# A change to a kernel

A Trainium2 kernel in Tile for eight cores. Each change is traced through the code before it is run; then its result is given, and at the end why.

## The inputs

From the reference program:

~~~python
D_MODEL = 1024
BATCH = 1
SEQ = 512
DEPTH = 1
HEAD_DIM = 64
RWKV_HEADS = 8
RWKV_WIDTH = RWKV_HEADS * HEAD_DIM
ATT_Q_HEADS = 8
ATT_KV_HEADS = 2
ATT_GROUP = ATT_Q_HEADS // ATT_KV_HEADS
ATT_WIDTH = ATT_Q_HEADS * HEAD_DIM
KV_WIDTH = ATT_KV_HEADS * HEAD_DIM
WINDOW = 128
BLOCK = 128
DECAY_LORA = 32
ICLR_LORA = 32
GATE_LORA = 96
D_FF = 2816
N_BRANCH = 2
RMS_EPS = 1e-6
GN_EPS = 64e-5
RWKV_COLS = 3 * RWKV_WIDTH + DECAY_LORA + ICLR_LORA + GATE_LORA
ATT_COLS = ATT_WIDTH + 2 * KV_WIDTH
GATE_COLS = N_BRANCH * D_MODEL
IN_COLS = RWKV_COLS + ATT_COLS + GATE_COLS
kernel_name = "rwkv7_swa_sink_macaron_hybrid"
_first_inputs = setup_float32
_narrow_inputs = setup_float32
~~~

The reference program's inputs, by name, type and shape, before any split over the cores:

~~~text
x: bfloat16 [1, 512, 1024]
ffn1_norm: bfloat16 [1, 1024]
ffn1_w_gate: bfloat16 [1, 1024, 2816]
ffn1_w_up: bfloat16 [1, 1024, 2816]
ffn1_w_down: bfloat16 [1, 2816, 1024]
mix_norm: bfloat16 [1, 1024]
w_in: bfloat16 [1, 1024, 4512]
rwkv_mu: bfloat16 [1, 1696]
rwkv_w0: bfloat16 [1, 512]
rwkv_w_lora_up: bfloat16 [1, 32, 512]
rwkv_a0: bfloat16 [1, 512]
rwkv_a_lora_up: bfloat16 [1, 32, 512]
rwkv_g_lora_up: bfloat16 [1, 96, 512]
rwkv_k_k: bfloat16 [1, 512]
rwkv_k_a: bfloat16 [1, 512]
rwkv_r_k: bfloat16 [1, 8, 64]
rwkv_ln_w: bfloat16 [1, 512]
rwkv_ln_b: bfloat16 [1, 512]
attn_q_norm: bfloat16 [1, 64]
attn_k_norm: bfloat16 [1, 64]
attn_sinks: bfloat16 [1, 8]
w_branch_rwkv: bfloat16 [1, 512, 1024]
w_branch_attn: bfloat16 [1, 512, 1024]
w_out: bfloat16 [1, 1024, 1024]
ffn2_norm: bfloat16 [1, 1024]
ffn2_w_gate: bfloat16 [1, 1024, 2816]
ffn2_w_up: bfloat16 [1, 1024, 2816]
ffn2_w_down: bfloat16 [1, 2816, 1024]
final_norm: bfloat16 [1, 1024]
~~~

## The kernel

This version passes the check below. Parts that the changes do not touch are left out, as marked.

~~~python
import contextlib
from concourse import mybir, bass
RG = [list(range(8))]
BF = mybir.dt.bfloat16
F32 = mybir.dt.float32
U16 = mybir.dt.uint16
ACT = mybir.ActivationFunctionType
OP = mybir.AluOpType
AX = mybir.AxisListType
EXP_SET = "exp_and_others"
D, T, FF, NW = 1024, 512, 352, 800
MT = [(0, 128), (128, 128), (256, 96)]
def input_shard_spec():
    s = ("core_a", "core_b", "hbm")
    spec = {}
    for f in ("ffn1", "ffn2"):
        spec[f + "_w_gate"] = (None, None, s)
        spec[f + "_w_up"] = (None, None, s)
        spec[f + "_w_down"] = (None, s, None)
    for n in ("rwkv_w0", "rwkv_a0", "rwkv_k_k", "rwkv_k_a", "rwkv_ln_w", "rwkv_ln_b", "attn_sinks"):
        spec[n] = (None, s)
    spec["rwkv_r_k"] = (None, s, None)
# ... lines 23 to 25 left out
def kernel(tc, ins, outs):
    nc = tc.nc
    mm = nc.tensor.matmul
    act = nc.scalar.activation
    V, G = nc.vector, nc.gpsimd
    with tc.sbuf_pool(name="sb", bufs=1) as sb, tc.sbuf_pool(name="tmp", bufs=2) as tp, tc.psum_pool(
        name="psb", bufs=6
    ) as ppb, tc.psum_pool(name="psa", bufs=2) as ppa:
        def bank(name, dt=F32, tag="b"):
            pool = ppb if tag == "b" else ppa
            return pool.tile([128, 512] if dt == F32 else [128, 1024], dt, name=name, tag=tag)
        def late(inst, after):
            tc.add_manual_dep(
                inst.ins, after.ins.name,
                mybir.DependencyInfo(mybir.DependencyClass.Sync, mybir.DependencyReason.DATA), reason="late",
            )
        def const_mask(name, shape, dt, steps):
            t = sb.tile(shape, dt, name=name)
            G.memset(t[:], 1.0)
            for pat, cop, base, cm in steps:
                G.affine_select(
                    out=t[:], in_=t[:], pattern=pat, compare_op=cop, fill=0.0, base=base, channel_multiplier=cm
                )
            return t
        ident = const_mask("ident", [128, 128], BF, [([[-1, 128]], OP.is_equal, 0, 1)])
        ones = sb.tile([128, 128], BF, name="ones")
        V.memset(ones[:], 1.0)
        onew = sb.tile([128, 512], BF, name="onew", tag="f2a")
        V.memset(onew[:], 1.0)
        onef = sb.tile([128, 128], F32, name="onef")
        V.memset(onef[:], 1.0)
        dcol = sb.tile([128, 1], BF, name="dcol")
        V.memset(dcol[:], 1.0 / D)
        mhalf = sb.tile([128, 8], F32, name="mhalf")
        V.memset(mhalf[:], -0.5)
        identf = sb.tile([128, 128], F32, name="identf")
        V.tensor_copy(identf[:], ident[:])
        pid = nc.sync.partition_id()
        xt = [sb.tile([128, D], BF, name=f"x{i}", tag=f"x{i}") for i in range(4)]
# ... lines 65 to 67 left out
        def load_ffn(f, after=None):
            ds = []
            for nm in ("gate", "up"):
                t = sb.tile([128, 8, FF], BF, name=f"{f}{nm}", tag=f"w{nm}")
# ... lines 72 to 75 left out
            t = sb.tile([128, 3, D], BF, name=f"{f}down", tag="wdown")
# ... lines 77 to 82 left out
        rows = sb.tile([32, 128], BF, name="rows")
# ... lines 84 to 92 left out
        xo = sb.tile([64, D], BF, name="xo")
        nc.sync.dma_start(xo[:], ins["x"][0, bass.ds(pid * 64, 64), :])
        win = sb.tile([128, 8, NW], BF, name="win")
# ... lines 96 to 99 left out
        brow = sb.tile([1, 768], BF, name="brow")
# ... lines 101 to 110 left out
        wza = sb.tile([65, 128], BF, name="wza")
# ... lines 112 to 116 left out
        wgl = sb.tile([96, 64], BF, name="wgl")
# ... lines 118 to 126 left out
        frow = sb.tile([1, D], BF, name="frow")
        nc.sync.dma_start(frow[:], ins["final_norm"][0:1, :])
        up_i = const_mask("up_i", [128, 128], BF, [([[1, 128]], OP.is_ge, 0, -1)])
# ... lines 130 to 134 left out
        amask = sb.tile([128, 256], F32, name="amask")
        G.memset(amask[:], 0.0)
        G.affine_select(out=amask[:], in_=amask[:], pattern=[[1, 256]], compare_op=OP.is_gt, fill=-1e30, base=0, channel_multiplier=-1)
        G.affine_select(out=amask[:], in_=amask[:], pattern=[[-1, 256]], compare_op=OP.is_ge, fill=-1e30, base=128, channel_multiplier=1)
        sel = sb.tile([128, 4, 64], BF, name="sel")
        G.memset(sel[:], 0.0)
        pw_out = {}
        for n in ("LakT", "AT0", "A0", "MrbT", "MrkT"):
            pw_out[n] = sb.tile([128, 4, 128], BF, name=n)
            G.memset(pw_out[n][:], 0.0)
        def bc(ap, n=4):
            return ap.unsqueeze(1).to_broadcast([ap.shape[0], n, ap.shape[1]])
        E_ = mybir.EngineType
        order = tc.manual_schedule(engines={E_.PE, E_.Activation, E_.DVE, E_.Pool})
        order.__enter__()
        selb = sb.tile([128, 16], F32, name="selb")
# ... lines 151 to 153 left out
        pairm = sb.tile([128, 2, 64], F32, name="pairm")
        for h in range(2):
            V.tensor_tensor(pairm[:, h, :], identf[:, 0:64], identf[:, 64:128], OP.add)
        def warm(src, n):
            wu = bank("wu", tag="a")
            for _ in range(n):
                n_ = src.shape[-1]
                mm(wu[:, 0:n_], lhsT=ident[:], rhs=src, start=True, stop=True, skip_group_check=True)
# ... lines 162 to 164 left out
        cols = sb.tile([128, 32], F32, name="cols")
# ... lines 166 to 169 left out
        ss1 = sb.tile([128, 4], F32, name="ss1")
        xps = [bank(f"xps{k}", BF) for k in range(4)]
        for i in range(4):
            junk = tp.tile([128, D], BF, name="junk", tag="j2")
# ... lines 174 to 180 left out
        rs1 = sb.tile([128, 4], F32, name="rs1")
        V.tensor_scalar(ss1[:], ss1[:], 1.0 / D, 1e-6, OP.mult, OP.add)
        G.tensor_tensor(rs1[:], ss1[:], mhalf[:, 0:4], OP.pow)
        xn = [sb.tile([128, 4, T], BF, name=f"xn{h}", tag=f"xe{h}") for h in range(2)]
# ... lines 185 to 190 left out
        rb1 = sb.tile([128, T], F32, name="rb1")
        def make_rb1():
            dg1 = sb.tile([128, 4, 128], F32, name="dg1", tag="f2a")
            prb = bank("prb", tag="a")
            for i in range(4):
                V.tensor_scalar(dg1[:, i, :], identf[:], rs1[:, i : i + 1], None, OP.mult)
                mm(prb[:, i * 128 : i * 128 + 128], lhsT=onef[:], rhs=dg1[:, i, :], start=(i == 0), stop=(i == 3))
            act(rb1[:], prb[:], ACT.Copy)
        hs_last = [None]
        def ffn(f, rhs, rb, recv, cc, first=None, khalf=False):
            ps_, hs, sgs = {}, [], []
            for mi in range(3):
                ps_["gate", mi] = bank(f"pgate{mi}")
            for ks in (range(4), range(4, 8)) if khalf else ():
                for mi, (m0, mn) in enumerate(MT):
                    for k in ks:
                        mm(
                            ps_["gate", mi][0:mn, :], lhsT=w[f + "gate"][:, k, m0 : m0 + mn], rhs=rhs(k),
                            start=(k == 0), stop=(k == 7),
                        )
            for nm in ("gate", "up"):
                for mi, (m0, mn) in enumerate(MT):
                    if nm == "up":
                        ps_[nm, mi] = bank(f"p{nm}{mi}")
                    p = ps_[nm, mi]
                    if nm == "up" or not khalf:
                        for k in range(8):
                            mm(p[0:mn, :], lhsT=w[f + nm][:, k, m0 : m0 + mn], rhs=rhs(k), start=(k == 0), stop=(k == 7))
                    if first is not None:
                        first()
                        first = None
                    if nm == "gate":
                        tg = sb.tile([128, T], F32, name="tg", tag=f"ft{mi}")
                        V.tensor_tensor(tg[0:mn, :], p[0:mn, :], rb[0:mn, :], OP.mult)
                        act(tg[0:mn, :], tg[0:mn, :], ACT.Silu)
                        V.scalar_tensor_tensor(tg[0:mn, :], tg[0:mn, :], 0.5, rb[0:mn, :], OP.mult, OP.mult)
                        sgs.append(tg)
                    else:
                        h = sb.tile([128, T], BF, name=f"ffh{mi}")
                        V.tensor_tensor(
                            h[0:mn, :].rearrange("p (i s q) -> p s i q", i=4, s=8),
                            sgs[mi][0:mn, :].rearrange("p (s i q) -> p s i q", i=4, s=8),
                            p[0:mn, :].rearrange("p (s i q) -> p s i q", i=4, s=8), OP.mult,
                        )
                        hs.append(h)
                        hs_last[0] = hs[0]
            for q in range(4):
                part = sb.tile([128, 4, 256], BF, name=f"part{q}")
                for a in range(2):
                    pd = bank("pd", tag="ab"[a])
                    for ii in range(2):
                        i = 2 * a + ii
                        for mi, (m0, mn) in enumerate(MT):
                            mm(
                                pd[:, ii * 256 : ii * 256 + 256], lhsT=hs[mi][0:mn, i * 128 : i * 128 + 128],
                                rhs=w[f + "down"][0:mn, mi, q * 256 : q * 256 + 256], start=(mi == 0), stop=(mi == 2),
                            )
                    dst = part[:, 2 * a : 2 * a + 2, :].rearrange("p i d -> p (i d)")
                    if a == 0:
                        V.tensor_copy(dst, pd[:])
                    else:
                        act(dst, pd[:], ACT.Copy)
                inc = cc.remote_dma_broadcast_einops(
                    recv[q][:].rearrange("p i d -> p (i d)"), part[:].rearrange("p i d -> p (i d)"),
                    remote_sem=cc.sems[q], rearrange="R (S q) F -> S (R q) F",
                )
                cc.wait_inc(cc.sems[q], inc, acquire=[recv[q][:]])
        def new_recv(n):
            return [sb.tile([128, 4, 256], BF, name=f"recv{n}{q}", tag=f"recv{q}") for q in range(4)]
        def new_every(n):
            return (
                [sb.tile([128, T, 4], BF, name=f"ev{n}{h}", tag=f"ev{h}" if n == 1 else f"xe{h}") for h in range(2)],
                sb.tile([128, 8, 64], F32, name=f"rbn{n}"),
            )
        recv = new_recv(1)
        ev1, rbm = new_every(1)
        c1s = contextlib.ExitStack()
        c1 = c1s.enter_context(
            tc.collective(replica_groups=RG, shared_outs=[t[:] for t in (*recv, *ev1, rbm)], sems=7)
        )
        ffn("ffn1", lambda k: xn[k // 4][:, k % 4, :], rb1, recv, c1, make_rb1)
# ... lines 272 to 274 left out
        icol = sb.tile([128, 2], F32, name="icol")
        V.tensor_scalar(icol[:], cols[:, 24:26], -1.0, 1.0, OP.mult, OP.add)
        nc.scalar.preload_act_table_set(EXP_SET)
        ps1 = [bank(f"ps1{h}") for h in range(2)]
# ... lines 279 to 284 left out
        def send_half(cc, s0, ps, half, gcol, ev, sq):
            pv = ps[half][:, 0:256].rearrange("p (k t) -> p k t", k=4)
            hb = sb.tile([128, 64, 4], BF, name=f"hb{half}")
            V.tensor_tensor(
                hb[:].rearrange("p t k -> p k t"), pv,
                cols[:, gcol + half * 4 : gcol + half * 4 + 4].unsqueeze(2).to_broadcast([128, 4, 64]), OP.mult,
            )
            inc = cc.remote_dma_broadcast_einops(
                ev[half][:].rearrange("p (r t) k -> p r (t k)", r=8), hb[:].rearrange("p t k -> p (t k)"),
                remote_sem=cc.sems[s0 + half], repeat="R p f -> S p R f",
            )
            cc.wait_inc(cc.sems[s0 + half], inc, acquire=[ev[half][:]])
            hb_last[0] = hb
            act(sq[:, half * 4 : half * 4 + 4, :], pv, ACT.Square)
        def send_rstd(cc, s0, sq, rb, mid):
            pm = bank("pm", tag="a")
            for k in range(8):
                mm(pm[0:64, 0:1], lhsT=sq[:, k, :], rhs=dcol[:], start=(k == 0), stop=(k == 7))
            rs = sb.tile([64, 1], F32, name="rs")
            V.tensor_scalar(rs[:], pm[0:64, 0:1], 1e-6, None, OP.add)
            G.tensor_tensor(rs[:], rs[:], mhalf[0:64, 0:1], OP.pow)
            dg = sb.tile([64, 64], F32, name="dg")
            V.tensor_scalar(dg[:], identf[0:64, 0:64], rs[:], None, OP.mult)
            pr_ = bank("prb2", tag="a")
            mm(pr_[:, 0:64], lhsT=onef[0:64, :], rhs=dg[:], start=True, stop=True)
            mid()
            rl = sb.tile([128, 64], F32, name="rl")
            V.tensor_copy(rl[:], pr_[:, 0:64])
            inc = cc.remote_dma_broadcast_einops(
                rb[:], rl[:], remote_sem=cc.sems[s0 + 2], repeat="R p f -> S p R f"
            )
            cc.wait_inc(cc.sems[s0 + 2], inc, acquire=[rb[:]])
        pb1 = bank("pb1", tag="b")
        mm(pb1[:], lhsT=ones[0:1, :], rhs=brow[:, 0:512], start=True, stop=True)
        bcv = sb.tile([128, 512], BF, name="bcv")
# ... lines 320 to 322 left out
        bcl = sb.tile([128, 129], F32, name="bcl")
        act(bcl[:], pb2[:, 0:129], ACT.Copy)
        snk8 = sb.tile([128, 1], F32, name="snk8")
        V.tensor_scalar(snk8[:], bcl[:, 128:129], 8.0, None, OP.mult)
        MU, KK, KA, RK, QN, KN = (bcv[:, a:b] for a, b in ((0, 192), (192, 256), (256, 320), (320, 384), (384, 448), (448, 512)))
        fnb = sb.tile([128, 512], BF, name="fnb")
        pb3 = bank("pb3", tag="b")
        for hh in range(2):
# ... lines 331 to 333 left out
            )
        act(fnb[:], pb3[:], ACT.Copy)
        qkn = sb.tile([64, 1], F32, name="qkn")
        V.tensor_tensor(qkn[:], cols[0:64, 26:27], cols[0:64, 27:28], OP.mult)
        x1f = sb.tile([128, 512], F32, name="x1f")
        sq1 = sb.tile([128, 8, 64], BF, name="sq", tag="sq")
        def sum_shard(q):
            for e in range(2):
                o = ps1[q // 2][:, (2 * q + e) % 4 * 64 : (2 * q + e) % 4 * 64 + 64]
                for i in range(4):
                    mm(o, lhsT=recv[q][:, i, e * 128 : e * 128 + 128], rhs=sel[:, i, :], start=False, stop=True, skip_group_check=True)
        def htok(k, i):
            return ev1[k // 4][:, i * 128 : i * 128 + 128, k % 4]
        def hall(k):
            return ev1[k // 4][:, :, k % 4]
        def t4(name, dt=BF):
            return sb.tile([128, 4, 64], dt, name=name)
        def b4(ap):
            return ap.unsqueeze(2).to_broadcast([128, 4, 64])
        def flat(t):
            return t[:].rearrange("p a b -> p (a b)")
        def gate_mm(p, j, ks):
            for k in ks:
                mm(p[:], lhsT=win[:, k, 544 + j * 128 : 672 + j * 128], rhs=hall(k), start=(k == 0), stop=(k == 7))
        def pl1_mm(ks):
            for k in ks:
                mm(pl1[0:64, :], lhsT=win[:, k, 192:256], rhs=hall(k), start=(k == 0), stop=(k == 7))
        def prk_mm(j, ks):
            for ii in range(2):
                for k in ks:
                    mm(
                        prk[j][:, ii * 192 : ii * 192 + 192], lhsT=htok(k, 2 * j + ii), rhs=win[:, k, 0:192],
                        start=(k == 0 and ii == 0), stop=True, skip_group_check=True,
                    )
        shp1 = sb.tile([64, T + 1], F32, name="shp1")
        lt = sb.tile([65, T], BF, name="lt")
# ... lines 370 to 375 left out
        sum_shard(3)
        send_half(c1, 4, ps1, 1, 8, ev1, sq1)
        pl1 = bank("pl1")
        prk = [bank(f"prk{j}") for j in range(2)]
        def first_half():
            pl1_mm(range(4))
            prk_mm(0, range(4))
            prk_mm(1, range(4))
        send_rstd(c1, 4, sq1, rbm, first_half)
        c1s.close()
        for h in range(2):
            act(x1f[:, h * 256 : h * 256 + 256], ps1[h][:, 0:256], ACT.Copy)
        gsrc = sb.tile([128, 8, 2, 64], BF, name="gsrc", tag="frow")
        gall = sb.tile([128, 8, 2, 64], BF, name="gall")
        yAll = sb.tile([128, 8, 64], BF, name="yAll")
        yRll = sb.tile([64, 8, 64], BF, name="yRll")
# ... lines 392 to 397 left out
        )
        def a2a(n, dst, src):
            inc = cy.remote_dma_broadcast_einops(dst, src, remote_sem=cy.sems[n], rearrange="R P S F -> S P R F")
            cy.wait_inc(cy.sems[n], inc, acquire=[dst])
        rbf = rbm[:].rearrange("p r t -> p (r t)")
        rt = sb.tile([128, 4], F32, name="rt")
        sho1 = sb.tile([64, T], F32, name="sho1", tag="x0")
        pm_ = sb.tile([128, 4, 192], BF, name="pmu", tag="brow")
        rkv = sb.tile([128, 4, 192], F32, name="rkv")
        def prk_src(i):
            return prk[i // 2][:, (i % 2) * 192 : (i % 2) * 192 + 192]
        pl1_mm(range(4, 8))
        prk_mm(0, range(4, 8))
# ... lines 411 to 424 left out
        pqk = [None, None]
        def qk_mm(j):
            pqk[j] = bank(f"pqk{j}", tag="a")
            for ii in range(2):
                for k in range(8):
                    mm(
                        pqk[j][:, ii * 192 : ii * 192 + 192], lhsT=htok(k, 2 * j + ii), rhs=win[:, k, 352:544],
                        start=(k == 0), stop=(k == 7),
                    )
        qk_mm(0)
# ... lines 435 to 446 left out
        th = sb.tile([128, 4, 128], F32, name="th", tag="f2a")
# ... lines 448 to 451 left out
        CW = -0.5 * 0.6065306597126334
        V.tensor_scalar(lw[:], th[:, :, 0:64], 1.0, CW, OP.add, OP.mult)
        aa = t4("aa", F32)
# ... lines 455 to 462 left out
        qk_mm(1)
# ... lines 464 to 467 left out
        r_, k_, v_ = rkv[:, :, 0:64], rkv[:, :, 64:128], rkv[:, :, 128:192]
        kkr = t4("kkr", F32)
        V.tensor_tensor(kkr[:], k_, bc(KK), OP.mult)
        E2 = sb.tile([128, 2, 4, 64], BF, name="E2")
# ... lines 472 to 477 left out
        kss = sb.tile([128, 4], F32, name="kss")
# ... lines 479 to 483 left out
        kin = sb.tile([128, 4], F32, name="kin")
        TR1 = sb.tile([128, 4, 128], BF, name="TR1")
        TR2 = sb.tile([128, 4, 192], BF, name="TR2")
        G.tensor_tensor(TR1[:, :, 64:128], r_, Ei, OP.mult)
        G.tensor_tensor(kin[:], kss[:], mhalf[:, 0:4], OP.pow)
        qkv = sb.tile([128, 4, 192], F32, name="qkv")
        qsq = [sb.tile([128, 2, 128], F32, name=f"qsq{j}", tag=f"part{2 + j}") for j in range(2)]
        qf = sb.tile([128, 4, 2], F32, name="qf")
        for j in range(2):
            act(qsq[j][:], pqk[j][:, 0:384].rearrange("p (a b) -> p a b", a=2)[:, :, 0:128], ACT.Square)
            act(qkv[:, 2 * j : 2 * j + 2, :].rearrange("p a b -> p (a b)"), pqk[j][:, 0:384], ACT.Copy)
            if j == 0:
                Er = t4("Er")
                act(flat(Er), pc2[:, 0:256], ACT.Exp)
                Pc = sb.tile([64, 2, 64], F32, name="Pc")
                act(flat(Pc), pc2[0:64, 320:448], ACT.Exp)
        k2 = t4("k2", F32)
# ... lines 501 to 519 left out
        gths = [sb.tile([128, T], F32, name=f"gth{j}", tag=f"ft{j}") for j in range(2)]
# ... lines 521 to 524 left out
        Ts = [
            sb.tile([128, 4, 128], BF, name=f"T{j}", **({"tag": "x1"} if j == 0 else {})) for j in range(3)
# ... lines 527 to 535 left out
        vm = sb.tile([128, 4], F32, name="vm")
        V.tensor_reduce(vm[:], v_, AX.X, OP.add)
        act(flat(Ts[2]), pts[2][:, 0:512], ACT.Copy)
        T1, T2, T3 = (t[:] for t in Ts)
        V.tensor_scalar(vm[:], vm[:], 1.0 / 64, None, OP.mult)
        lo, hi = slice(0, 64), slice(64, 128)
        def pair_mm(lhs, rhs, sl):
            p = bank("pw")
            for i in range(4):
                mm(p[:, i * 128 : i * 128 + 128], lhsT=lhs[sl, i, :], rhs=rhs[sl, i, :], start=True, stop=True)
            return p
        def pair_mask(p, mask, name):
            o = pw_out[name]
            V.copy_predicated(o[:], bc(mask[:].bitcast(U16)), p[:].rearrange("p (a b) -> p a b", a=4))
            return o
# ... lines 551 to 555 left out
        AT = pair_mask(pAT, up_s, "AT0")
        A = pair_mask(pA0, lo_s, "A0")
# ... lines 558 to 563 left out
        qraw = t4("qraw")
        G.tensor_tensor(kb[:], qkv[:, :, 64:128], qf[:, :, 1:2].to_broadcast([128, 4, 64]), OP.mult)
        G.tensor_copy(qraw[:], qkv[:, :, 0:64])
        G.tensor_tensor(vb[:], qkv[:, :, 128:192], b4(rt[:]), OP.mult)
        shp2 = sb.tile([96, T + 1], F32, name="shp2")
        sho2 = sb.tile([96, T], F32, name="sho2", tag="x2")
        G.memset(shp2[:, 0:1], 0.0)
        pl2 = [None]
        def pl2_mm(ks):
            for k in ks:
                mm(pl2[0][0:96, :], lhsT=win[:, k, 256:352], rhs=hall(k), start=(k == 0), stop=(k == 7))
        act(gths[1][:], pgt[1][:], ACT.Copy)
        pl2[0] = bank("pl2", tag="a")
        pl2_mm(range(8))
        X = sb.tile([128, 4, 128], BF, name="X")
        st = []
        for s in range(2):
# ... lines 581 to 583 left out
            st.append([px, pxv, AT[:, 2 * s : 2 * s + 2, :], A[:, 2 * s : 2 * s + 2, :]])
        def cp(eng, o, i):
            if eng == "a":
                act(o, i, ACT.Copy)
            else:
                V.tensor_copy(o, i)
        qkT = sb.tile([64, 2, T], BF, name="qkT", tag="x3")
        pqt = [None, None]
        def qk_transpose(c, src):
            pqt[c] = bank("pqt", BF, "a")
            for i in range(4):
                nc.tensor.transpose(pqt[c][0:64, i * 128 : i * 128 + 128], src[:, i, :], ident[:])
        def qk_evac(c):
            act(qkT[:, c, :], pqt[c][0:64, 0:512], ACT.Copy, **({"scale": qkn[:]} if c == 0 else {}))
        sc = [sb.tile([128, 2, 256], F32, name=f"sc{j}", tag=f"part{j}") for j in range(2)]
        pscs = [None, None]
        G.memset(sc[0][:, 0, 0:128], -1e30)
        def scores(j):
            psc = bank("psc", tag="a")
            pscs[j] = psc
            for ii in range(2):
                i = 2 * j + ii
                if i == 0:
                    mm(psc[:, 128:256], lhsT=qkT[:, 0, 0:128], rhs=qkT[:, 1, 0:128], start=True, stop=True)
                else:
                    mm(
                        psc[:, ii * 256 : ii * 256 + 256], lhsT=qkT[:, 0, i * 128 : i * 128 + 128],
                        rhs=qkT[:, 1, i * 128 - 128 : i * 128 + 128], start=True, stop=True,
                    )
        mx = sb.tile([128, 4], F32, name="mx")
        nmx = sb.tile([128, 4], F32, name="nmx")
        pr = sb.tile([128, 4, 256], BF, name="pr", tag="xo")
        den = sb.tile([128, 4], F32, name="den")
        esk = sb.tile([128, 4], F32, name="esk")
        def masked(i):
            c0 = 128 if i == 0 else 0
            V.scalar_tensor_tensor(
                sc[i // 2][:, i % 2, c0:256], pscs[i // 2][:, i % 2 * 256 + c0 : i % 2 * 256 + 256], qf[:, i, 0:1],
                amask[:, c0:256], OP.mult, OP.add,
            )
        def row_max(j):
            js = slice(2 * j, 2 * j + 2)
            V.tensor_reduce(mx[:, js], sc[j][:], AX.X, OP.max)
            V.tensor_scalar(nmx[:, js], mx[:, js], snk8[:], -0.125, OP.max, OP.mult)
        def exps(j):
            for i in (2 * j, 2 * j + 1):
                act(pr[:, i, :], sc[j][:, i % 2, :], ACT.Exp, bias=nmx[:, i : i + 1], scale=0.125, accum_out=den[:, i : i + 1])
        def probs():
            act(esk[:], nmx[:], ACT.Exp, bias=bcl[:, 128:129])
            V.tensor_tensor(den[:], den[:], esk[:], OP.add)
            V.reciprocal(den[:], den[:])
            for i in range(4):
                V.tensor_scalar(pr[:, i, :], pr[:, i, :], den[:, i : i + 1], None, OP.mult)
        prT = sb.tile([128, 4, 2, 128], BF, name="prT", tag="recv1")
        yA = sb.tile([128, 8, 64], BF, name="yA")
        def attend():
            ppt = [bank("ppt", BF, "a") for _ in range(2)]
            for i in range(4):
                for c in range(2):
                    if i or c:
                        nc.tensor.transpose(
                            ppt[i // 2][:, i % 2 * 256 + c * 128 : i % 2 * 256 + c * 128 + 128], pr[:, i, c * 128 : c * 128 + 128], ident[:]
                        )
            pf_ = prT[:].rearrange("p a c b -> p (a c b)")
            V.tensor_copy(pf_[:, 128:512], ppt[0][:, 128:512])
            act(pf_[:, 512:1024], ppt[1][:, 0:512], ACT.Copy)
            po = bank("po")
            first = True
            for i in range(4):
                for c in range(2):
                    if i == 0 and c == 0:
                        continue
                    mm(
                        po[64:128, i * 128 : i * 128 + 128], lhsT=vb[:, i - 1 + c, :], rhs=prT[:, i, c, :],
                        start=first, stop=(i == 3 and c == 1),
                    )
                    first = False
            act(yA[64:128].rearrange("p a b -> p (a b)"), po[64:128, :], ACT.Copy)
        yR = sb.tile([64, 8, 64], BF, name="yR")
        sgb = sb.tile([96, T], BF, name="sgb")
        Bh, Kh = t4("Bh"), t4("Kh")
        dP = sb.tile([64, 2, 64], F32, name="dP")
        gt, gl, rkk, qv = t4("gt", F32), t4("gl", F32), t4("rkk", F32), t4("qv", F32)
        bon = sb.tile([128, 4], F32, name="bon")
        for lev in range(7):
# ... lines 669 to 686 left out
            for s in range(2):
                xb = tp.tile([128, 2, 128], BF, name="xb", tag=f"xb{s}")
                xbs.append(xb)
                cp("aa"[s] if lev == 6 else "av"[s], flat(xb), st[s][0][:, 0:256])
                if lev < 6:
                    nxt = tp.tile([128, 4, 128], BF, name="nxt", tag=f"nxt{s}")
# ... lines 693 to 701 left out
            if lev == 0:
                act(shp2[:, 1 : T + 1], pl2[0][0:96, :], ACT.Copy)
                qk_transpose(1, kb)
                G.tensor_tensor(shp2[:, 1 : T + 1], shp2[:, 1 : T + 1], rbf[0:96, :], OP.mult)
                G.tensor_scalar(sho2[:], shp2[:, 0:T], cols[0:96, 25:26], None, OP.mult)
                G.tensor_scalar(shp2[:, 1 : T + 1], shp2[:, 1 : T + 1], icol[0:96, 1:2], None, OP.mult)
                G.tensor_tensor(sho2[:], sho2[:], shp2[:, 1 : T + 1], OP.add)
            elif lev == 1:
                qk_evac(1)
                qk_transpose(0, qraw)
                G.tensor_tensor(rkk[:], r_, k2[:], OP.mult)
                G.tensor_tensor(rkk[:], rkk[:], bc(RK), OP.mult)
            elif lev == 2:
                qk_evac(0)
                G.tensor_tensor(Kh[:], k2[:], Er[:], OP.mult)
                G.tensor_tensor(Bh[:], bbr[:], Er[:], OP.mult)
                G.tensor_tensor(Bh[:], Bh[:], b4(kin[:]), OP.mult)
            elif lev == 3:
                scores(0)
                V.tensor_reduce(bon[:], rkk[:], AX.X, OP.add)
                G.tensor_tensor(dP[:], Pc[:], bc(ident[0:64, 0:64], 2), OP.mult)
                G.tensor_tensor(qv[:], v_, b4(bon[:]), OP.mult)
                G.tensor_tensor(qv[:], qv[:], bc(bcl[:, 64:128]), OP.add)
            elif lev == 4:
                act(sho2[:], sho2[:], ACT.Tanh, scale=0.5)
                scores(1)
                G.tensor_scalar(sgb[:], sho2[:], 1.0, 0.5, OP.add, OP.mult)
                G.tensor_tensor(gths[0][:], gths[0][:], rbf, OP.mult)
                G.tensor_tensor(gths[1][:], gths[1][:], rbf, OP.mult)
            elif lev == 5:
                pMb, pMk = pair_mm(T3, T1, hi), pair_mm(T2, T1, hi)
                MrbT = pair_mask(pMb, up_i, "MrbT")
                MrkT = pair_mask(pMk, up_i, "MrkT")
# ... lines 735 to 738 left out
                for i in range(4):
                    mm(pQ[0:64, i * 128 : i * 128 + 128], lhsT=TR1[:, i, 64:128], rhs=ident[:], start=(i == 0), stop=True, skip_group_check=True)
                act(gths[0][:], gths[0][:], ACT.Tanh, scale=0.5)
                G.tensor_scalar(gsrc[:, :, 0, :], gths[0][:].rearrange("p (s t) -> p s t", s=8), 1.0, 0.5, OP.add, OP.mult)
        cp("a", X[:, 0:2, :].rearrange("p a b -> p (a b)"), st[0][0][:, 0:256])
        cp("a", X[:, 2:4, :].rearrange("p a b -> p (a b)"), st[1][0][:, 0:256])
        W = lambda i: X[:, i, 0:64]
        Z = lambda i: X[:, i, 64:128]
        pG = bank("pG")
        GT = sb.tile([64, 2, 64], F32, name="GT")
# ... lines 749 to 751 left out
        mm(pG[0:64, 128:192], lhsT=W(2), rhs=Bh[:, 2, :], start=True, stop=True)
        mm(pH[0:64, 128:192], lhsT=Bh[:, 2, :], rhs=Z(2), start=False, stop=True, skip_group_check=True)
        pg_ = bank("pgl")
        for i in range(4):
            mm(pg_[:, i * 64 : i * 64 + 64], lhsT=sgb[:, i * 128 : i * 128 + 128], rhs=wgl[:], start=True, stop=True)
        act(flat(gt), pg_[:, 0:256], ACT.Copy)
        G.tensor_tensor(gl[:], gt[:], bc(bcl[:, 0:64]), OP.mult)
        G.tensor_tensor(qv[:], qv[:], gt[:], OP.mult)
        S = sb.tile([64, 3, 64], F32, name="S")
        Sb = sb.tile([64, 3, 64], BF, name="Sb")
        def state(c):
            o = pH[0:64, c * 64 : c * 64 + 64]
            mm(o, lhsT=GT[:, c - 1, :], rhs=S[:, c - 1, :], start=False, stop=True, skip_group_check=True)
            if c < 2:
                V.tensor_copy(S[:, c, :], o)
                act(Sb[:, c, :], S[:, c, :], ACT.Copy)
            else:
                V.tensor_copy(Sb[:, c, :], o)
# ... lines 770 to 775 left out
        QT = sb.tile([64, 4, 128], BF, name="QT")
        act(flat(QT), pQ[0:64, :], ACT.Copy)
        state(1)
        masked(1)
        pY = bank("pY")
        for i in range(4):
# ... lines 782 to 785 left out
        row_max(0)
# ... lines 787 to 791 left out
        pYv = pY[:, 0:256].rearrange("p (a b) -> p a b", a=4)
        ysq = t4("ysq", F32)
        act(ysq[:], pYv, ACT.Square)
        yg = t4("yg", F32)
        V.tensor_tensor(yg[:], pYv, gl[:], OP.mult)
        yss = sb.tile([128, 4], F32, name="yss")
        V.tensor_reduce(yss[:], ysq[:], AX.X, OP.add)
        V.tensor_scalar(yss[:], yss[:], 1.0 / 64, 64e-5, OP.mult, OP.add)
        yrs = sb.tile([128, 4], F32, name="yrs")
        G.tensor_tensor(yrs[:], yss[:], mhalf[:, 0:4], OP.pow)
        exps(0)
        masked(2)
        masked(3)
        V.tensor_tensor(yg[:], yg[:], b4(yrs[:]), OP.mult)
        yo = t4("yo")
        V.tensor_tensor(yo[:], yg[:], qv[:], OP.add)
        row_max(1)
        pyt = bank("pyt", BF)
        for i in range(4):
            nc.tensor.transpose(pyt[0:64, i * 128 : i * 128 + 128], yo[:, i, :], ident[:])
        V.tensor_copy(yR[:].rearrange("p a b -> p (a b)"), pyt[0:64, 0:512])
        a2a(2, yRll[:], yR[:])
        exps(1)
        probs()
        act(gths[1][:], gths[1][:], ACT.Tanh, scale=0.5)
        G.tensor_scalar(gsrc[:, :, 1, :], gths[1][:].rearrange("p (s t) -> p s t", s=8), 1.0, 0.5, OP.add, OP.mult)
        a2a(0, gall[:].rearrange("p r j t -> p r (j t)"), gsrc[:].rearrange("p s j t -> p s (j t)"))
        ps2 = [bank(f"ps2{h}") for h in range(2)]
        for h in range(2):
            mm(ps2[h][:, 0:256], lhsT=identf[:], rhs=x1f[:, h * 256 : h * 256 + 256], start=True, stop=True, skip_group_check=True)
        attend()
        a2a(1, yAll[64:128], yA[64:128])
        wb = sb.tile([128, 8, D], BF, name="wb")
        late(nc.sync.dma_start(wb[64:128, :, :], ins["w_branch_attn"][0].rearrange("(r p) d -> p r d", p=64)), gate_inst)
        late(nc.sync.dma_start(wb[0:64, :, :], ins["w_branch_rwkv"][0].rearrange("(r p) d -> p r d", p=64)), gate_inst)
        wo = sb.tile([128, 8, D], BF, name="wo")
# ... lines 828 to 831 left out
        def branch(p, wsl, yt, dts, d0=0):
            for dt in dts:
                for r in range(8):
                    mm(
                        p[:, (dt - d0) * 64 : (dt - d0) * 64 + 64], lhsT=wb[wsl, r, dt * 128 : dt * 128 + 128], rhs=yt[wsl, r, :],
                        start=(dt == d0 and r == 0), stop=True, skip_group_check=True,
                    )
        def gated(p, j, half, name, c0=None):
            c0 = half * 256 if c0 is None else c0
            m = sb.tile([128, 4, 64], BF, name=f"{name}{half}")
            V.tensor_tensor(
                m[:], p[:, c0 : c0 + 256].rearrange("p (k t) -> p k t", k=4),
                gall[:, half * 4 : half * 4 + 4, j, :], OP.mult,
            )
            return m
        def proj_out(ms, ks, dts):
            for k in ks:
                for dt in dts:
                    mm(
                        ps2[dt // 4][:, dt % 4 * 64 : dt % 4 * 64 + 64], lhsT=wo[:, k, dt * 128 : dt * 128 + 128], rhs=ms[k // 4][:, k % 4, :],
                        start=False, stop=True, skip_group_check=True,
                    )
# ... lines 854 to 861 left out
        x2f = sb.tile([128, 512], F32, name="x2f", tag="x1f")
        sq2 = sb.tile([128, 8, 64], BF, name="sq2", tag="sq")
# ... lines 864 to 871 left out
        oall = [sb.tile([128, 8, 256], BF, name=f"oall{h}", tag=f"ev{h}") for h in range(2)]
# ... lines 873 to 889 left out
        fss = sb.tile([128, 1], F32, name="fss")
        fj = tp.tile([128, 512], F32, name="fj", tag="j2")
# ... lines 892 to 894 left out
        fr = sb.tile([128, 1], F32, name="fr")
        V.tensor_scalar(fr[:], pf[:, 0:1], 1.0 / D, 1e-6, OP.mult, OP.add)
        G.tensor_tensor(fr[:], fr[:], mhalf[:, 0:1], OP.pow)
        ob = sb.tile([128, 512], BF, name="ob")
# ... lines 899 to 910 left out
~~~

## The check

Each version is built for the chip and then run in the instruction-level simulator with its race detector on. The run must end, and the outputs must be finite and agree with the reference within bounds. A version can fail by a data race, a semaphore race, a deadlock, NaN or inf, wrong values, a read of memory that it has not written, or a refusal by the build. The simulator fills memory that was never written with NaN and refuses most reads of bytes that still belong to an earlier tile. Tile gives a tile its slot at its first write; tiles of one tag take their slots in the order in which the code first writes them, while other ready work may be reordered; a deadlock over slots is found when the kernel is built.

## Change 1, to the kernel above

~~~diff
--- before.py
+++ after.py
@@ -197,7 +197,7 @@
                 mm(prb[:, i * 128 : i * 128 + 128], lhsT=onef[:], rhs=dg1[:, i, :], start=(i == 0), stop=(i == 3))
             act(rb1[:], prb[:], ACT.Copy)
         hs_last = [None]
-        def ffn(f, rhs, rb, recv, cc, first=None, khalf=False):
+        def ffn(f, rhs, rb, recv, cc, first=None, khalf=False, after_silu=None):
             ps_, hs, sgs = {}, [], []
             for mi in range(3):
                 ps_["gate", mi] = bank(f"pgate{mi}")
@@ -225,6 +225,8 @@
                         act(tg[0:mn, :], tg[0:mn, :], ACT.Silu)
                         V.scalar_tensor_tensor(tg[0:mn, :], tg[0:mn, :], 0.5, rb[0:mn, :], OP.mult, OP.mult)
                         sgs.append(tg)
+                        if mi == 2 and after_silu is not None:
+                            after_silu()
                     else:
                         h = sb.tile([128, T], BF, name=f"ffh{mi}")
                         V.tensor_tensor(
@@ -268,13 +270,12 @@
         c1 = c1s.enter_context(
             tc.collective(replica_groups=RG, shared_outs=[t[:] for t in (*recv, *ev1, rbm)], sems=7)
         )
-        ffn("ffn1", lambda k: xn[k // 4][:, k % 4, :], rb1, recv, c1, make_rb1)
+        ffn("ffn1", lambda k: xn[k // 4][:, k % 4, :], rb1, recv, c1, make_rb1, after_silu=lambda: nc.scalar.preload_act_table_set(EXP_SET))
         rt_ps2 = bank("rt_ps2", BF, "a")
         nc.tensor.transpose(rt_ps2[:, 0:32], rows[:], ident[0:32, 0:32])
         V.tensor_copy(cols[:, 8:32], rt_ps2[:, 8:32])
         icol = sb.tile([128, 2], F32, name="icol")
         V.tensor_scalar(icol[:], cols[:, 24:26], -1.0, 1.0, OP.mult, OP.add)
-        nc.scalar.preload_act_table_set(EXP_SET)
         ps1 = [bank(f"ps1{h}") for h in range(2)]
         for k in range(8):
             mm(
@@ -296,10 +297,12 @@
             cc.wait_inc(cc.sems[s0 + half], inc, acquire=[ev[half][:]])
             hb_last[0] = hb
             act(sq[:, half * 4 : half * 4 + 4, :], pv, ACT.Square)
-        def send_rstd(cc, s0, sq, rb, mid):
+        def send_rstd(cc, s0, sq, rb, mid, pre=None):
             pm = bank("pm", tag="a")
             for k in range(8):
                 mm(pm[0:64, 0:1], lhsT=sq[:, k, :], rhs=dcol[:], start=(k == 0), stop=(k == 7))
+            if pre is not None:
+                pre()
             rs = sb.tile([64, 1], F32, name="rs")
             V.tensor_scalar(rs[:], pm[0:64, 0:1], 1e-6, None, OP.add)
             G.tensor_tensor(rs[:], rs[:], mhalf[0:64, 0:1], OP.pow)
@@ -322,8 +325,6 @@
         mm(pb2[:, 0:129], lhsT=ones[0:1, :], rhs=brow[:, 512:641], start=True, stop=True)
         bcl = sb.tile([128, 129], F32, name="bcl")
         act(bcl[:], pb2[:, 0:129], ACT.Copy)
-        snk8 = sb.tile([128, 1], F32, name="snk8")
-        V.tensor_scalar(snk8[:], bcl[:, 128:129], 8.0, None, OP.mult)
         MU, KK, KA, RK, QN, KN = (bcv[:, a:b] for a, b in ((0, 192), (192, 256), (256, 320), (320, 384), (384, 448), (448, 512)))
         fnb = sb.tile([128, 512], BF, name="fnb")
         pb3 = bank("pb3", tag="b")
@@ -333,8 +334,6 @@
                 start=True, stop=True,
             )
         act(fnb[:], pb3[:], ACT.Copy)
-        qkn = sb.tile([64, 1], F32, name="qkn")
-        V.tensor_tensor(qkn[:], cols[0:64, 26:27], cols[0:64, 27:28], OP.mult)
         x1f = sb.tile([128, 512], F32, name="x1f")
         sq1 = sb.tile([128, 8, 64], BF, name="sq", tag="sq")
         def sum_shard(q):
@@ -375,14 +374,19 @@
         sum_shard(2)
         sum_shard(3)
         send_half(c1, 4, ps1, 1, 8, ev1, sq1)
+        warm(win[:, 0, 0:512], 4)
         pl1 = bank("pl1")
         prk = [bank(f"prk{j}") for j in range(2)]
         def first_half():
+            warm(win[:, 0, 0:512], 8)
             pl1_mm(range(4))
             prk_mm(0, range(4))
-            prk_mm(1, range(4))
-        send_rstd(c1, 4, sq1, rbm, first_half)
+        send_rstd(c1, 4, sq1, rbm, first_half, lambda: warm(win[:, 0, 0:512], 3))
         c1s.close()
+        snk8 = sb.tile([128, 1], F32, name="snk8")
+        V.tensor_scalar(snk8[:], bcl[:, 128:129], 8.0, None, OP.mult)
+        qkn = sb.tile([64, 1], F32, name="qkn")
+        V.tensor_tensor(qkn[:], cols[0:64, 26:27], cols[0:64, 27:28], OP.mult)
         for h in range(2):
             act(x1f[:, h * 256 : h * 256 + 256], ps1[h][:, 0:256], ACT.Copy)
         gsrc = sb.tile([128, 8, 2, 64], BF, name="gsrc", tag="frow")
@@ -407,6 +411,7 @@
         def prk_src(i):
             return prk[i // 2][:, (i % 2) * 192 : (i % 2) * 192 + 192]
         pl1_mm(range(4, 8))
+        prk_mm(1, range(4))
         prk_mm(0, range(4, 8))
         prt = bank("prt", tag="a")
         for i in range(4):
@@ -431,7 +436,14 @@
                         pqk[j][:, ii * 192 : ii * 192 + 192], lhsT=htok(k, 2 * j + ii), rhs=win[:, k, 352:544],
                         start=(k == 0), stop=(k == 7),
                     )
-        qk_mm(0)
+        shp2 = sb.tile([96, T + 1], F32, name="shp2")
+        sho2 = sb.tile([96, T], F32, name="sho2", tag="x2")
+        G.memset(shp2[:, 0:1], 0.0)
+        pl2 = bank("pl2", tag="a")
+        for k in range(8):
+            mm(pl2[0:96, :], lhsT=win[:, k, 256:352], rhs=hall(k), start=(k == 0), stop=(k == 7))
+        act(shp2[:, 1 : T + 1], pl2[0:96, :], ACT.Copy)
+        G.tensor_tensor(shp2[:, 1 : T + 1], shp2[:, 1 : T + 1], rbf[0:96, :], OP.mult)
         pza = bank("pza")
         for i in range(4):
             mm(pza[:, i * 128 : i * 128 + 128], lhsT=lt[:, i * 128 : i * 128 + 128], rhs=wza[:], start=(i == 0), stop=(i == 3))
@@ -460,6 +472,7 @@
         pc2 = bank("pc2")
         mm(pc2[:, 0:256], lhsT=lo_s[:], rhs=lwf, start=True, stop=True)
         mm(pc2[0:64, 256:512], lhsT=ones[:, 0:64], rhs=lwf, start=True, stop=True)
+        qk_mm(0)
         qk_mm(1)
         for j in range(2):
             V.tensor_tensor(
@@ -486,6 +499,8 @@
         TR2 = sb.tile([128, 4, 192], BF, name="TR2")
         G.tensor_tensor(TR1[:, :, 64:128], r_, Ei, OP.mult)
         G.tensor_tensor(kin[:], kss[:], mhalf[:, 0:4], OP.pow)
+        G.tensor_scalar(sho2[:], shp2[:, 0:T], cols[0:96, 25:26], None, OP.mult)
+        G.scalar_tensor_tensor(sho2[:], shp2[:, 1 : T + 1], icol[0:96, 1:2], sho2[:], OP.mult, OP.add)
         qkv = sb.tile([128, 4, 192], F32, name="qkv")
         qsq = [sb.tile([128, 2, 128], F32, name=f"qsq{j}", tag=f"part{2 + j}") for j in range(2)]
         qf = sb.tile([128, 4, 2], F32, name="qf")
@@ -565,16 +580,7 @@
         G.tensor_tensor(kb[:], qkv[:, :, 64:128], qf[:, :, 1:2].to_broadcast([128, 4, 64]), OP.mult)
         G.tensor_copy(qraw[:], qkv[:, :, 0:64])
         G.tensor_tensor(vb[:], qkv[:, :, 128:192], b4(rt[:]), OP.mult)
-        shp2 = sb.tile([96, T + 1], F32, name="shp2")
-        sho2 = sb.tile([96, T], F32, name="sho2", tag="x2")
-        G.memset(shp2[:, 0:1], 0.0)
-        pl2 = [None]
-        def pl2_mm(ks):
-            for k in ks:
-                mm(pl2[0][0:96, :], lhsT=win[:, k, 256:352], rhs=hall(k), start=(k == 0), stop=(k == 7))
         act(gths[1][:], pgt[1][:], ACT.Copy)
-        pl2[0] = bank("pl2", tag="a")
-        pl2_mm(range(8))
         X = sb.tile([128, 4, 128], BF, name="X")
         st = []
         for s in range(2):
@@ -687,7 +693,7 @@
             for s in range(2):
                 xb = tp.tile([128, 2, 128], BF, name="xb", tag=f"xb{s}")
                 xbs.append(xb)
-                cp("aa"[s] if lev == 6 else "av"[s], flat(xb), st[s][0][:, 0:256])
+                cp("av"[s], flat(xb), st[s][0][:, 0:256])
                 if lev < 6:
                     nxt = tp.tile([128, 4, 128], BF, name="nxt", tag=f"nxt{s}")
                     st[s][2], st[s][3] = nxt[:, 0:2, :], nxt[:, 2:4, :]
@@ -700,48 +706,45 @@
                 for ii in range(2):
                     mm(pxv[:, ii, :], lhsT=ATs[:, ii, :], rhs=xbs[s][:, ii, :], start=False, stop=True, skip_group_check=True)
             if lev == 0:
-                act(shp2[:, 1 : T + 1], pl2[0][0:96, :], ACT.Copy)
                 qk_transpose(1, kb)
-                G.tensor_tensor(shp2[:, 1 : T + 1], shp2[:, 1 : T + 1], rbf[0:96, :], OP.mult)
-                G.tensor_scalar(sho2[:], shp2[:, 0:T], cols[0:96, 25:26], None, OP.mult)
-                G.tensor_scalar(shp2[:, 1 : T + 1], shp2[:, 1 : T + 1], icol[0:96, 1:2], None, OP.mult)
-                G.tensor_tensor(sho2[:], sho2[:], shp2[:, 1 : T + 1], OP.add)
-            elif lev == 1:
-                qk_evac(1)
-                qk_transpose(0, qraw)
-                G.tensor_tensor(rkk[:], r_, k2[:], OP.mult)
-                G.tensor_tensor(rkk[:], rkk[:], bc(RK), OP.mult)
-            elif lev == 2:
-                qk_evac(0)
                 G.tensor_tensor(Kh[:], k2[:], Er[:], OP.mult)
                 G.tensor_tensor(Bh[:], bbr[:], Er[:], OP.mult)
                 G.tensor_tensor(Bh[:], Bh[:], b4(kin[:]), OP.mult)
+            elif lev == 1:
+                act(sho2[:], sho2[:], ACT.Tanh, scale=0.5)
+                qk_evac(1)
+                qk_transpose(0, qraw)
+                G.tensor_tensor(dP[:], Pc[:], bc(ident[0:64, 0:64], 2), OP.mult)
+                G.tensor_scalar(sgb[:], sho2[:], 1.0, 0.5, OP.add, OP.mult)
+            elif lev == 2:
+                qk_evac(0)
+                G.tensor_tensor(rkk[:], r_, k2[:], OP.mult)
+                G.tensor_tensor(rkk[:], rkk[:], bc(RK), OP.mult)
+                pMb = pair_mm(T3, T1, hi)
+                MrbT = pair_mask(pMb, up_i, "MrbT")
             elif lev == 3:
                 scores(0)
+                G.tensor_tensor(gths[0][:], gths[0][:], rbf, OP.mult)
+                G.tensor_tensor(gths[1][:], gths[1][:], rbf, OP.mult)
+            elif lev == 4:
+                scores(1)
+                pMk = pair_mm(T2, T1, hi)
+                MrkT = pair_mask(pMk, up_i, "MrkT")
+            elif lev == 5:
                 V.tensor_reduce(bon[:], rkk[:], AX.X, OP.add)
-                G.tensor_tensor(dP[:], Pc[:], bc(ident[0:64, 0:64], 2), OP.mult)
                 G.tensor_tensor(qv[:], v_, b4(bon[:]), OP.mult)
                 G.tensor_tensor(qv[:], qv[:], bc(bcl[:, 64:128]), OP.add)
-            elif lev == 4:
-                act(sho2[:], sho2[:], ACT.Tanh, scale=0.5)
-                scores(1)
-                G.tensor_scalar(sgb[:], sho2[:], 1.0, 0.5, OP.add, OP.mult)
-                G.tensor_tensor(gths[0][:], gths[0][:], rbf, OP.mult)
-                G.tensor_tensor(gths[1][:], gths[1][:], rbf, OP.mult)
-            elif lev == 5:
-                pMb, pMk = pair_mm(T3, T1, hi), pair_mm(T2, T1, hi)
-                MrbT = pair_mask(pMb, up_i, "MrbT")
-                MrkT = pair_mask(pMk, up_i, "MrkT")
                 pH = bank("pH")
                 for c in range(3):
                     mm(pH[0:64, c * 64 : c * 64 + 64], lhsT=Kh[:, c, :], rhs=vc[:, c, :], start=(c == 0), stop=True, skip_group_check=True)
                 pQ = bank("pQ")
                 for i in range(4):
                     mm(pQ[0:64, i * 128 : i * 128 + 128], lhsT=TR1[:, i, 64:128], rhs=ident[:], start=(i == 0), stop=True, skip_group_check=True)
-                act(gths[0][:], gths[0][:], ACT.Tanh, scale=0.5)
-                G.tensor_scalar(gsrc[:, :, 0, :], gths[0][:].rearrange("p (s t) -> p s t", s=8), 1.0, 0.5, OP.add, OP.mult)
+                pg_ = bank("pgl")
+                for i in range(4):
+                    mm(pg_[:, i * 64 : i * 64 + 64], lhsT=sgb[:, i * 128 : i * 128 + 128], rhs=wgl[:], start=True, stop=True)
         cp("a", X[:, 0:2, :].rearrange("p a b -> p (a b)"), st[0][0][:, 0:256])
-        cp("a", X[:, 2:4, :].rearrange("p a b -> p (a b)"), st[1][0][:, 0:256])
+        cp("v", X[:, 2:4, :].rearrange("p a b -> p (a b)"), st[1][0][:, 0:256])
         W = lambda i: X[:, i, 0:64]
         Z = lambda i: X[:, i, 64:128]
         pG = bank("pG")
@@ -751,12 +754,10 @@
         mm(pG[0:64, 64:128], lhsT=W(1), rhs=Bh[:, 1, :], start=True, stop=True)
         mm(pG[0:64, 128:192], lhsT=W(2), rhs=Bh[:, 2, :], start=True, stop=True)
         mm(pH[0:64, 128:192], lhsT=Bh[:, 2, :], rhs=Z(2), start=False, stop=True, skip_group_check=True)
-        pg_ = bank("pgl")
-        for i in range(4):
-            mm(pg_[:, i * 64 : i * 64 + 64], lhsT=sgb[:, i * 128 : i * 128 + 128], rhs=wgl[:], start=True, stop=True)
         act(flat(gt), pg_[:, 0:256], ACT.Copy)
+        qvb = t4("qvb")
         G.tensor_tensor(gl[:], gt[:], bc(bcl[:, 0:64]), OP.mult)
-        G.tensor_tensor(qv[:], qv[:], gt[:], OP.mult)
+        G.tensor_tensor(qvb[:], qv[:], gt[:], OP.mult)
         S = sb.tile([64, 3, 64], F32, name="S")
         Sb = sb.tile([64, 3, 64], BF, name="Sb")
         def state(c):
@@ -775,6 +776,8 @@
             mm(pQ[0:64, i * 128 : i * 128 + 128], lhsT=W(i), rhs=MrbT[:, i, :], start=False, stop=True, skip_group_check=True)
         QT = sb.tile([64, 4, 128], BF, name="QT")
         act(flat(QT), pQ[0:64, :], ACT.Copy)
+        act(gths[0][:], gths[0][:], ACT.Tanh, scale=0.5)
+        G.tensor_scalar(gsrc[:, :, 0, :], gths[0][:].rearrange("p (s t) -> p s t", s=8), 1.0, 0.5, OP.add, OP.mult)
         state(1)
         masked(1)
         pY = bank("pY")
@@ -783,42 +786,44 @@
             mm(y, lhsT=MrkT[:, i, :], rhs=vc[:, i, :], start=(i == 0), stop=True, skip_group_check=True)
             mm(y, lhsT=MrbT[:, i, :], rhs=Z(i), start=False, stop=True, skip_group_check=True)
         state(2)
-        row_max(0)
         for i in range(1, 4):
             mm(
                 pY[:, i * 64 : i * 64 + 64], lhsT=QT[:, i, :], rhs=Sb[:, i - 1, :],
                 start=False, stop=True, skip_group_check=True,
             )
+        act(gths[1][:], gths[1][:], ACT.Tanh, scale=0.5)
         pYv = pY[:, 0:256].rearrange("p (a b) -> p a b", a=4)
         ysq = t4("ysq", F32)
         act(ysq[:], pYv, ACT.Square)
-        yg = t4("yg", F32)
-        V.tensor_tensor(yg[:], pYv, gl[:], OP.mult)
         yss = sb.tile([128, 4], F32, name="yss")
         V.tensor_reduce(yss[:], ysq[:], AX.X, OP.add)
         V.tensor_scalar(yss[:], yss[:], 1.0 / 64, 64e-5, OP.mult, OP.add)
         yrs = sb.tile([128, 4], F32, name="yrs")
         G.tensor_tensor(yrs[:], yss[:], mhalf[:, 0:4], OP.pow)
-        exps(0)
-        masked(2)
-        masked(3)
-        V.tensor_tensor(yg[:], yg[:], b4(yrs[:]), OP.mult)
-        yo = t4("yo")
-        V.tensor_tensor(yo[:], yg[:], qv[:], OP.add)
-        row_max(1)
-        pyt = bank("pyt", BF)
-        for i in range(4):
-            nc.tensor.transpose(pyt[0:64, i * 128 : i * 128 + 128], yo[:, i, :], ident[:])
-        V.tensor_copy(yR[:].rearrange("p a b -> p (a b)"), pyt[0:64, 0:512])
-        a2a(2, yRll[:], yR[:])
-        exps(1)
-        probs()
-        act(gths[1][:], gths[1][:], ACT.Tanh, scale=0.5)
         G.tensor_scalar(gsrc[:, :, 1, :], gths[1][:].rearrange("p (s t) -> p s t", s=8), 1.0, 0.5, OP.add, OP.mult)
         a2a(0, gall[:].rearrange("p r j t -> p r (j t)"), gsrc[:].rearrange("p s j t -> p s (j t)"))
+        yg = t4("yg")
+        V.tensor_tensor(yg[:], pYv, gl[:], OP.mult)
+        row_max(0)
         ps2 = [bank(f"ps2{h}") for h in range(2)]
         for h in range(2):
             mm(ps2[h][:, 0:256], lhsT=identf[:], rhs=x1f[:, h * 256 : h * 256 + 256], start=True, stop=True, skip_group_check=True)
+        pyt = bank("pyt")
+        for i in range(4):
+            mm(pyt[0:64, i * 128 : i * 128 + 128], lhsT=qvb[:, i, :], rhs=ident[:], start=(i == 0), stop=True, skip_group_check=True)
+        warm(win[:, 0, 0:512], 3)
+        dgy = sb.tile([128, 4, 128], BF, name="dgy")
+        for i in range(4):
+            V.tensor_scalar(dgy[:, i, :], ident[:], yrs[:, i : i + 1], None, OP.mult)
+            mm(pyt[0:64, i * 128 : i * 128 + 128], lhsT=yg[:, i, :], rhs=dgy[:, i, :], start=False, stop=True, skip_group_check=True)
+        exps(0)
+        V.tensor_copy(yR[:].rearrange("p a b -> p (a b)"), pyt[0:64, :])
+        a2a(2, yRll[:], yR[:])
+        masked(2)
+        masked(3)
+        row_max(1)
+        exps(1)
+        probs()
         attend()
         a2a(1, yAll[64:128], yA[64:128])
         wb = sb.tile([128, 8, D], BF, name="wb")
~~~

### Trace

1. The diff, hunk by hunk.
 - `ffn` gains `after_silu`, called after gate `mi == 2`. It carries the `EXP_SET` preload that stood after ffn1.
 - `send_rstd` gains `pre`, run after the `pm` matmuls.
 - `snk8` and `qkn` move behind `c1s.close()`.
 - `warm` calls of 4, 3 and 8 matmuls are added (tag "a"). `prk_mm(1, range(4))` moves behind `pl1_mm(range(4, 8))`.
 - `pl2`, `shp2` and `sho2` move up to the old place of `qk_mm(0)`, which moves next to `qk_mm(1)`. A `G.scalar_tensor_tensor` replaces a scalar multiply and an add.
 - The level work is reshuffled: `Kh`/`Bh` at 0, `sgb` at 1, `pMb` at 2, gate products at 3, `pMk` at 4, `bon`/`qv`/`pH`/`pQ`/`pgl` at 5. Two copies change engine.
 - `qvb` (BF) is new. The gate tanhs and `a2a(0)` move up, `pyt` becomes F32 and is accumulated, and `dgy` is new.

2. Activation tables. In ffn1 the last Silu is `mi == 2`, and the hook runs after it. What follows on ScalarE inside `ffn` is `act(dst, pd[:], ACT.Copy)`; the Trainium skill's ScalarE page says copy is filler in every set. `make_rb1` is called at the first gate tile and only copies. A later ffn2 call without the argument gets None. No Silu falls after the preload in ffn1.

3. Tag "a" around `send_rstd`, two slots. `wu`(4) takes s0, `pm` s1, `wu`(3) s0 again since nothing reads the first. Then `pr_` takes a free slot, say s0, and stays live until `rl`. Inside `mid`, `wu`(8) needs s1, so PE waits for `V.tensor_scalar(rs[:], pm[0:64, 0:1], ...)`. Does that DVE instruction stand behind anything that needs the warm matmuls? It precedes `dg` and needs only `pm`. No cycle.

4. Warm operands: `win[:, 0, 0:512]` is [128,512] bf16, the output is 512 fp32 columns, one bank. `win` has 800 columns. `wu` is never read, so its values do not matter.

5. `snk8` and `qkn`. Their sources `bcl` and `cols` are written earlier. The printed first reads are `row_max` and `qk_evac(0)`, both far below the new position.

6. `prk_mm(1, range(4))`. It reads `ev1[0]`, already read by `prk_mm(0, range(4))`. For `ii=0,k=0` it has start set, which clears the bank; for `ii=1,k=0` the bits of columns 192:384 are clear, so it overwrites. The continuation for k 4..7 lies in left-out lines after `prk_mm(0, range(4, 8))`. Tag "b" here holds ps1 (2), pl1 and prk (2): five.

7. `pl2` moved. `prt` used tag "a" before it. `pl2` is evacuated by `act(shp2[:, 1 : T + 1], pl2[0:96, :], ACT.Copy)` directly after its matmuls, so both slots can later go to `pqk[0]` and `pqk[1]`. Column 0 of `shp2` is set by `G.memset`, columns 1..512 by the copy, so `shp2[:, 0:T]` is fully written. `rbf` exists before this point. `sho2` takes tag x2 after `xt[2]`; its first write is the Pool `tensor_scalar`. Is `pqk[0]` read between the old and new places? The printed readers, `qsq` and `qkv`, come later; lines 435 to 446, 448 to 451 and 455 to 462 are left out.

8. `G.scalar_tensor_tensor(sho2[:], shp2[:, 1 : T + 1], icol[0:96, 1:2], sho2[:], OP.mult, OP.add)`. All operands are SBUF F32 starting at partition 0, with 96 rows and 512 elements; in-place with the same pattern. The result is shift·mix + current·(1−mix), as the removed pair gave. Is the opcode legal on GpSimd? The printed kernel uses it only on `V`. The Trainium skill does not say which engines accept it; no PSUM operand is involved. This stays an open risk.

9. Levels 0 to 5, data. `Kh` and `Bh` at level 0 need `k2`, `Er`, `bbr`, `kin`, used in the same form before. At level 1 the tanh of `sho2` follows the Pool writes, and `sgb` follows the tanh. At level 2 `rkk` is complete, and level 5 reduces it into `bon`, then `qv`. `gths` are scaled at level 3 and tanh'd after `QT`. Each read has its writer ahead under the same name.

10. Tag "b" in the levels, six slots. Two accumulators `st[s][0]` persist. At level 2 `pMb` needs one bank, released by `copy_predicated`; level 4 repeats this with `pMk`. At level 5 `pH`, `pQ` and `pgl` stay: 2+3 = 5. Level 6 builds no `nxt` (`if lev < 6`), and lines 669 to 686 are left out. Afterwards `pG` makes six, and the X copies have already released the accumulators' banks in program order. `act(flat(gt), pg_[:, 0:256], ...)` frees `pgl`. Would PE ever wait on an evacuation that stands behind it? None of the printed ones does.

11. `pgl`: four matmuls each start at disjoint columns and nothing accumulates, so clearing bits leaves the data. `sgb` was ready at level 1.

12. The tail on tag "a". `psc` 0 and 1 hold both slots. Does `warm(win[:, 0, 0:512], 3)` block, since `masked(2)` and `masked(3)` now come after it? They release only `psc` 1. `psc` 0 is read by `masked(0)` and `masked(1)`; `masked(1)` is printed before `pY` (`masked(0)` is in left-out lines). If `masked(0)` ran earlier, as `row_max(0)` requires, `wu` takes that slot. `attend` then needs two slots: `wu`'s, and that of `psc` 1 after `masked(3)`, which precedes it on DVE. This closes.

13. `pyt`. i=0 has start and clears quadrants 0 and 1 of the bank; i=1..3 overwrite clear columns. By the Trainium skill's PSUM page a matmul without `first_mm` adds where the bit is set. The second round therefore adds `yg_i.T @ diag(yrs_i)`, [64,128], onto `qvb_i.T`. The sum is (yg·yrs + qv·gt) transposed, the same as the old `yo` transposed. `warm` goes to another bank. All lhsT/rhs pairs are bf16. The copy to `yR` is 512 columns of fp32 to bf16. Rounding `yg` and `qvb` separately to bf16 is of the same order as rounding `yo`.

14. DVE order at the tail: `yss`, `yg`, `row_max(0)`, four `dgy` writes, then the `yR` copy. `dgy` waits for `yrs` on Pool, which waits for `yss`, earlier on DVE. Pool then writes `gsrc[..., 1, :]` after the gths[1] tanh, which precedes `ysq` on ScalarE. `exps(0)` follows `row_max(0)`. No circle.

15. `a2a` order becomes 0, 2, 1; each has its own `cy.sems[n]`, and every core issues the same order. Both halves of `gsrc` are written before `a2a(0)`. SBUF grows by about 1 KiB; the total cannot be formed.

16. Weighing. No race, cycle, unwritten read or wrong accumulation followed from the printed lines. The riskiest new PSUM access is the accumulation into `pyt`, closed by `start=(i == 0)` on its first round only. What remains is the build's view of the Pool `scalar_tensor_tensor`, for which no rule is at hand; a refusal there would be met first. The forecast is that the version passes, with that refusal as the main alternative.

Verdict before the run: it passes the check (chance of passing: 57 in 100).

### Result

The version was refused by the build.

~~~text
ValueError: I-762: Engine Pool is invalid for TensorScalarPtr instruction. Must be DVE. A scalar_tensor_tensor runs only on the Vector engine (DVE), and the compiler refuses the program. Use nc.vector.scalar_tensor_tensor
~~~

## Trying a fix

Step 8 left this open. I-762 rejects `G.scalar_tensor_tensor(sho2[:], ...)`, the only printed one on Pool: TensorScalarPtr "Must be DVE". The repair must supply shift·mix plus current·(1−mix) with accepted instructions; the former Pool scalar multiply and add do so at the new place, leaving DVE's order alone.

~~~diff
--- before.py
+++ after.py
@@ -501,5 +501,6 @@
         G.tensor_tensor(kin[:], kss[:], mhalf[:, 0:4], OP.pow)
         G.tensor_scalar(sho2[:], shp2[:, 0:T], cols[0:96, 25:26], None, OP.mult)
-        G.scalar_tensor_tensor(sho2[:], shp2[:, 1 : T + 1], icol[0:96, 1:2], sho2[:], OP.mult, OP.add)
+        G.tensor_scalar(shp2[:, 1 : T + 1], shp2[:, 1 : T + 1], icol[0:96, 1:2], None, OP.mult)
+        G.tensor_tensor(sho2[:], sho2[:], shp2[:, 1 : T + 1], OP.add)
         qkv = sb.tile([128, 4, 192], F32, name="qkv")
         qsq = [sb.tile([128, 2, 128], F32, name=f"qsq{j}", tag=f"part{2 + j}") for j in range(2)]
~~~

Both instructions stood on Pool, with the same operands, in the version that passes. The in-place multiply follows the read of `shp2[:, 0:T]`, and no printed line reads `shp2` afterwards. No tile or bank is added. What the refusal may have hidden is a slot cycle in tag "b" at levels 5 and 6, where `pgl` takes one more bank across left-out lines, or too little SBUF for `dgy`. A pass remains likelier. Chance of passing: 73 in 100.

The patched version passed the check.

The run confirms that the build accepts the restored Pool pair and that the rest of the change passes the check; it shows nothing for a chip, where the patched version was not run. The patch cures the fault and gives up only the fused instruction. The forecast's "no printed line reads `shp2` afterwards" is false of the multiply: the restored add reads `shp2[:, 1 : T + 1]`. It holds after that add.

## Why change 1 failed

The engine alone decides the case: a `scalar_tensor_tensor` builds only for the Vector engine, whatever its operands. The rule comes from the build's message. Before the change the same sum was two Pool instructions at level 0, a `tensor_scalar` and a `tensor_tensor`, and every printed `scalar_tensor_tensor` was on `V`, so none of the printed lines met the limit.

On a chip. The build refuses this version, so no program exists and nothing reaches a chip.

The trace in hindsight. Step 8 reached the right instruction and asked the right question: "Is the opcode legal on GpSimd?" It saw that the printed kernel "uses it only on `V`" and left the matter as "an open risk". Step 16 then forecast a pass with the refusal as the alternative.

The weight was wrong. The removed code held a clue: on Pool the sum was spelled as a scalar multiply and an add, while `ffn` and `masked` use the fused form on `V`. That pattern pointed to a limit without proving one; certainty needed the builder's rule.

Step 10 is loose on the tag "b" banks. At level 5 it counts two accumulators plus `pH`, `pQ` and `pgl`, five, and omits any temporary from the left-out lines 669 to 686. The patched version leaves these lines as they were and passes, so no deadlock lay there.

Three smaller statements are wrong without bearing on the result. Step 1 says that the gate tanhs move up, but only the one on `gths[1]` does; the one on `gths[0]` moves down, from level 5 to behind the `QT` copy. Step 8 gives all operands 512 elements, but the scalar `icol[0:96, 1:2]` has one per partition. Step 15 says that SBUF grows by about 1 KiB, but per partition `qvb` adds 512 bytes and `dgy` 1024, while dropping `yo` and narrowing `yg` to BF save 512 each, so the growth is 512 bytes.

The run of the patched version showed no second fault. The hooks, warm matmuls, `pyt` accumulation and reordered sends stand unchanged in the patched version.

To carry over. When a change adds a `scalar_tensor_tensor` or moves one to another engine, check the engine before the data flow: the build accepts that instruction only on the Vector engine, however ordinary its operands are.
